# A change to a kernel

A Trainium2 kernel in Tile. Each change is traced through the code before it is run; then its result is given, and at the end why.

## The inputs

From the reference program:

~~~python
D_MODEL = 1024
BATCH = 1
SEQ = 1024
DEPTH = 2
MIX_WIDTH = D_MODEL
CONV_CH = MIX_WIDTH // 2
CONV_WIDTH = 31
SG_CH = MIX_WIDTH - CONV_CH
SG_HEADS = 4
SG_HEAD_DIM = SG_CH // SG_HEADS
SG_CHUNK = 128
IN_AB = 2 * CONV_CH + 2 * SG_CH
DIFF_HEAD_DIM = 64
DIFF_HEADS = D_MODEL // (2 * DIFF_HEAD_DIM)
Q_BLOCK = 128
N_BUCKETS = 32
MAX_DISTANCE = 128
D_FF = 4 * D_MODEL
N_EVEN = (DEPTH + 1) // 2
N_ODD = DEPTH // 2
RMS_EPS = 1e-6
LN_EPS = 1e-5
SUBLN_EPS = 1e-5
kernel_name = "hybrid_conv_gmlp_diffattn_adaln_encoder"
_drawn_inputs = setup_inputs
def setup_inputs(seed: int = 0) -> dict:
    key = jax.random.key(seed)
    ks = iter(jax.random.split(key, 40))
    nrm = lambda shape, s: jax.random.normal(next(ks), shape, jnp.float32) * s
    gain = lambda shape: 1.0 + nrm(shape, 0.02)
    D = D_MODEL
    return {
        "x": nrm((BATCH, SEQ, D), 1.0),
        "c": nrm((BATCH, D), 1.0),
        "mix_norm_g": gain((DEPTH, D)),
        "mix_mod_w": nrm((DEPTH, D, 3 * D), 0.5 * D ** -0.5),
        "mix_mod_b": nrm((DEPTH, 3 * D), 0.02),
        "ab_w_in": nrm((N_EVEN, D, IN_AB), D ** -0.5),
        "conv_w": nrm((N_EVEN, CONV_WIDTH, CONV_CH), CONV_WIDTH ** -0.5),
        "conv_b": nrm((N_EVEN, CONV_CH), 0.02),
        "conv_ln_g": gain((N_EVEN, CONV_CH)),
        "conv_ln_b": nrm((N_EVEN, CONV_CH), 0.02),
        "sg_ln_g": gain((N_EVEN, SG_CH)),
        "sg_ln_b": nrm((N_EVEN, SG_CH), 0.02),
        "sg_w": nrm((N_EVEN, SG_HEADS, SG_CHUNK, SG_CHUNK), SG_CHUNK ** -0.5),
        "sg_b": nrm((N_EVEN, SG_HEADS, SG_CHUNK), 0.02),
        "ab_w_out": nrm((N_EVEN, MIX_WIDTH, D), MIX_WIDTH ** -0.5),
        "attn_w_qkv": nrm((N_ODD, D, 3 * D), D ** -0.5),
        "lam_q1": nrm((N_ODD, DIFF_HEAD_DIM), 0.1),
        "lam_k1": nrm((N_ODD, DIFF_HEAD_DIM), 0.1),
        "lam_q2": nrm((N_ODD, DIFF_HEAD_DIM), 0.1),
        "lam_k2": nrm((N_ODD, DIFF_HEAD_DIM), 0.1),
        "subln_g": gain((N_ODD, 2 * DIFF_HEAD_DIM)),
        "attn_w_out": nrm((N_ODD, D, D), D ** -0.5),
        "rel_bias_table": nrm((N_BUCKETS, DIFF_HEADS), 0.2),
        "mlp_norm_g": gain((DEPTH, D)),
        "mlp_mod_w": nrm((DEPTH, D, 3 * D), 0.5 * D ** -0.5),
        "mlp_mod_b": nrm((DEPTH, 3 * D), 0.02),
        "mlp_w1": nrm((DEPTH, D, D_FF), D ** -0.5),
        "mlp_w2": nrm((DEPTH, D_FF, D), D_FF ** -0.5),
        "final_norm_g": gain((D,)),
    }
def setup_inputs(seed=0):
    import zlib
    import numpy as np
    out = dict(_drawn_inputs(seed))
    spreads = {}
    factors = {'mix_norm_g': 8.0,
     'conv_b': 64.0,
     'conv_ln_g': 64.0,
     'conv_ln_b': 64.0,
     'sg_ln_g': 8.0,
     'sg_ln_b': 8.0,
     'sg_b': 8.0,
     'lam_q1': 3.654,
     'lam_q2': 5.672,
     'lam_k2': 4.53,
     'subln_g': 64.0,
     'rel_bias_table': 28.517,
     'mlp_norm_g': 4.735,
     'final_norm_g': 7.55}
    for name, (base, spread) in spreads.items():
        noise = np.random.default_rng([zlib.crc32(name.encode()), seed]).standard_normal(out[name].shape)
        drawn = base * np.exp(spread * noise) if base else spread * noise
        out[name] = __import__('jax').numpy.asarray(drawn.astype(out[name].dtype))
    for name, factor in factors.items():
        out[name] = (out[name] * factor).astype(out[name].dtype)
    return out
~~~

## The kernel

This version passes the check below. Parts that the changes do not touch are left out, as marked.

~~~python
import math
from contextlib import ExitStack
import numpy as np
import concourse.bass as bass
import concourse.tile as tile
from concourse import mybir
from concourse._compat import with_exitstack
F32 = mybir.dt.float32
F32R = mybir.dt.float32r
AF = mybir.ActivationFunctionType
ALU = mybir.AluOpType
SB = bass.MemoryType.SB
PSUM = bass.MemoryType.PSUM
DRAM = bass.MemoryType.DRAM
P = 128
D = 1024
T = 1024
KT = D // P
C = 512
NC = T // C
H = 8
FF = 4096
NPH = 4
LAM_INIT = 0.8 - 0.6 * math.exp(-0.3)
RMS_EPS = 1e-6
LN_EPS = 1e-5
SUB_EPS = 1e-5
TAPS = 31
PAD = TAPS // 2
DVE_TAPS = 21
V_MIXG, V_MLPG, V_FING = 0, 16, 32
V_MODB = 40
V_CW = V_MODB + 96
V_CB = V_CW + 124
V_CLG, V_CLB = V_CB + 4, V_CB + 8
V_SLG, V_SLB = V_CB + 12, V_CB + 16
V_SUB = V_CB + 20
NV = V_SUB + 1
@with_exitstack
def trunk(ctx: ExitStack, tc: tile.TileContext, t_in, out):
    nc = tc.nc
    dve, act, pool, pe, sp = nc.vector, nc.scalar, nc.gpsimd, nc.tensor, nc.sync
    def f32(ap):
        return ap.bitcast(F32)
    def opened(**kw):
        return tc.tile_pool(reuse_waits="tile", **kw)
    const = ctx.enter_context(tc.tile_pool(name="const", bufs=1))
    dram = ctx.enter_context(tc.tile_pool(name="dram", bufs=1, space=DRAM))
    wp = ctx.enter_context(tc.tile_pool(name="wp", bufs=3))
    hp = ctx.enter_context(tc.tile_pool(name="hp", bufs=1))
    tmp = ctx.enter_context(tc.tile_pool(name="tmp", bufs=1))
    small = ctx.enter_context(tc.tile_pool(name="small", bufs=6))
    NOSYNC = mybir.DependencyInfo(mybir.DependencyClass.NoSync, mybir.DependencyReason.DATA)
    vec = const.tile([P, NV], F32, name="vec")
    mod = const.tile([P, 96], F32, name="mod")
    gA = const.tile([P, 32], F32, name="gA")
    ident = const.tile([P, P], F32, name="ident")
    ones_r = const.tile([P, P], F32R, name="ones_r")
    one = tmp.tile([P, P], F32, name="one", tag="sq", bufs=2)
# ... lines 60 to 62 left out
    eps_r = const.tile([P, 1], F32, name="eps_r")
    eps_l = const.tile([P, 1], F32, name="eps_l")
    pool.memset(eps_r, RMS_EPS)
    pool.memset(eps_l, LN_EPS)
    def load(dst, src):
        sp.dma_start(out=dst, in_=src)
    psb = []
    def bank():
        return psb[-1].tile([P, C], F32, name="ps", tag="mm")
    later = []
    def soon(fn, tiles=2):
        later.append([tiles, fn])
    def tick(n=1):
        for e in later:
            e[0] -= n
        while later and later[0][0] < 0:
            later.pop(0)[1]()
    def prep(src, own=None):
        raw = wp.tile([P, D], F32, name="raw", tag="raw", bufs=3)
        load(raw, src)
        hi = (own or wp).tile([P, D], F32R, name="whi", tag="whi", bufs=1 if own else 3)
        lo = (own or wp).tile([P, D], F32R, name="wlo", tag="wlo", bufs=1 if own else 3)
        act.copy(out=hi, in_=raw)
        pool.tensor_tensor(out=lo, in0=raw, in1=f32(hi), op=ALU.subtract)
        return hi, lo
    class Stream:
        def __init__(self, srcs, ahead=2):
            self.srcs, self.ahead, self.got, self.n = srcs, ahead, {}, 0
        def get(self, i):
            while self.n < min(len(self.srcs), i + 1 + self.ahead):
                self.got[self.n] = prep(self.srcs[self.n])
                self.n += 1
            return self.got[i]
    newest = [None]
    def mm3(ps, wh, wl, ah, al, first, last, resumed=False):
        pe.matmul(ps, wh, ah, start=first, stop=False, skip_group_check=resumed)
        pe.matmul(ps, wh, al, start=False, stop=False, skip_group_check=resumed)
        newest[0] = pe.matmul(ps, wl, ah, start=False, stop=last, skip_group_check=resumed)
    def kcol(k):
        return slice(k * P, (k + 1) * P)
    condp = ExitStack()
    cond = condp.enter_context(tc.tile_pool(name="cond", bufs=1, side="right"))
    cact = cond.tile([P, D], F32, name="cact")
    load(cact, bass.AP(t_in["c"].tensor, t_in["c"].offset, [[0, P], [1, D]]))
    csig = wp.tile([P, D], F32, name="raw", tag="raw", bufs=3)
    act.activation(out=csig, in_=cact, func=AF.Sigmoid)
    dve.tensor_tensor(out=cact, in0=cact, in1=csig, op=ALU.mult)
    def mod_unit(d, n, on_dve, after=None):
        raw = cond.tile([P, D], F32, name="mraw", tag="mraw", bufs=2)
        load(raw, t_in["modw"][d, n])
        acc = mod[:, d * 24 + n:d * 24 + n + 1]
        if on_dve:
            i = dve.tensor_tensor_reduce(out=raw, in0=raw, in1=cact, op0=ALU.mult, op1=ALU.add,
                                         scale=1.0, scalar=0.0, accum_out=acc)
        else:
            i = pool.tensor_tensor(out=raw, in0=raw, in1=cact, op=ALU.mult)
            act.activation(out=raw, in_=raw, func=AF.Copy, accum_out=acc)
        if after is not None:
            tc.add_manual_dep(i.ins, after.ins.name, NOSYNC, reason="in the background")
    G_COL = [V_MIXG, V_MLPG, V_MIXG + 8, V_MLPG + 8]
    def mod_fin(d, n0, n1):
        cols = slice(d * 24 + n0, d * 24 + n1)
        vb = slice(V_MODB + d * 24 + n0, V_MODB + d * 24 + n1)
        dve.tensor_tensor(out=mod[:, cols], in0=mod[:, cols], in1=vec[:, vb], op=ALU.add)
        if 8 <= n0 < 16:
            a, b = n0 - 8, n1 - 8
            dve.scalar_tensor_tensor(out=gA[:, d * 8 + a:d * 8 + b], in0=mod[:, cols], scalar=1.0,
                                     in1=vec[:, G_COL[d] + a:G_COL[d] + b], op0=ALU.add, op1=ALU.mult)
    def shift(d, m):
        return mod[:, d * 24 + m:d * 24 + m + 1]
    def gate(d, m):
        return mod[:, d * 24 + 16 + m:d * 24 + 17 + m]
    def gcol(d, m):
        return gA[:, d * 8 + m:d * 8 + m + 1]
    def vcol(v):
        return vec[:, v:v + 1]
    background = []
    def bg(n=1):
        for _ in range(n):
            if background:
                background.pop(0)()
    def queue_mod(d, groups, after=None):
        for n0 in groups:
            for n in range(n0, n0 + 8):
                on_dve = d != 1 or n % 2 == 0
                background.append(lambda d=d, n=n, on_dve=on_dve: mod_unit(d, n, on_dve, after or newest[0]))
            background.append(lambda d=d, n0=n0: mod_fin(d, n0, n0 + 8))
    def pin(after):
        t = act.preload_act_table_set("natural_log_exp_and_others")
        tc.add_manual_dep(t.ins, after.ins.name, NOSYNC, reason="table load")
        return t
    def rstd_of(ps, n, eps_t, width=C, after=None):
        v = tmp.tile([P, C], F32, name="v", tag="ht", bufs=3)[:, :width]
        dve.tensor_scalar(out=v, in0=ps, scalar1=1.0 / n, scalar2=eps_t, op0=ALU.mult, op1=ALU.add)
        return newton(v, ps, 1.0 / n, eps_t, width, after)
    def newton(v, src, scale, bias, width=C, after=None):
        ln = tmp.tile([P, C], F32, name="ln", tag="ln")[:, :width]
# ... lines 160 to 163 left out
        r = tmp.tile([P, C], F32, name="r", tag="r", bufs=2)[:, :width]
# ... lines 165 to 170 left out
    class Norm:
        def __init__(self, on_pe=False):
            self.on_pe = on_pe
            self.s, self.n, self.rstd, self.last = {}, {}, {}, {}
        def add(self, c, xt, width=C):
            n = self.n[c] = self.n.get(c, 0) + 1
            sq = tmp.tile([P, C], F32, name="sq", tag="sq", bufs=2)[:, :width]
# ... lines 178 to 184 left out
            elif n == 2:
                ss = tmp.tile([P, C], F32, name="ss", tag="ss", bufs=2)[:, :width]
# ... lines 187 to 190 left out
        def fin(self, c, width=C, pinned=False):
            if not self.on_pe:
                ps = bank()[:, :width]
                self.last[c] = pe.matmul(ps, ones, self.s[c], start=True, stop=True)
                self.s[c] = ps
            self.rstd[c] = rstd_of(self.s[c], D, eps_r, width, self.last[c] if pinned else None)
        def h(self, c, m, xt, d):
            t = tmp.tile([P, C], F32, name="ht", tag="ht", bufs=3)
            dve.scalar_tensor_tensor(out=t, in0=xt, scalar=gcol(d, m), in1=self.rstd[c], op0=ALU.mult, op1=ALU.mult)
            if d % 2:
                hf = hp.tile([P, C], F32, name="hf", tag="h", bufs=32)
                act.activation(out=hf, in_=t, func=AF.Identity, bias=shift(d, m))
                return hf
            hh = hp.tile([P, C], F32R, name="hh", tag="h", bufs=32)
            hl = hp.tile([P, C], F32R, name="hl", tag="h", bufs=32)
            if m % 2 and d > 1:
                act.activation(out=t, in_=t, func=AF.Identity, bias=shift(d, m))
                act.copy(out=hh, in_=t)
# ... lines 209 to 213 left out
    def split(out_h, out_l, src, lo_eng=None):
        act.copy(out=out_h, in_=src)
        (lo_eng or dve).tensor_tensor(out=out_l, in0=src, in1=f32(out_h), op=ALU.subtract)
    def open_x():
        st = ExitStack()
        xp = st.enter_context(opened(name="xp", bufs=1, side="right"))
        return st, [[xp.tile([P, C], F32, name=f"x{m}_{c}") for c in range(NC)] for m in range(KT)]
# ... lines 221 to 225 left out
    def upd(ps, d, m, c, xin=None):
        xo = x[m][c]
        dve.scalar_tensor_tensor(out=xo, in0=ps, scalar=gate(d, m), in1=xo if xin is None else xin,
                                 op0=ALU.mult, op1=ALU.add)
    def gemm(ps, w, acts, ks, c, first=True, last=True):
        wh, wl = w
        for k in ks:
            mm3(ps, wh[:, kcol(k)], wl[:, kcol(k)], acts[k][c][0], acts[k][c][1],
                first and k == ks[0], last and k == ks[-1])
    ks8 = list(range(KT))
    def project(get_w, acts, order, d, dn, pinned=False, part=None):
# ... lines 237 to 259 left out
        for g in groups:
            w = [get_w(m) for m in g]
            for c in range(NC):
                if g[0] == 5 and c == 1:
                    for m in range(5):
                        nrm.add(1, x[m][1])
                for m, wm in zip(g, w):
                    tick()
                    ps = bank()
                    gemm(ps, wm, acts, order, c)
# ... lines 270 to 272 left out
                if g[0] == 5:
                    def ready(c=c):
                        nrm.fin(c, pinned=pinned and c == 0)
                        for m in range(KT):
                            hn[m][c] = nrm.h(c, m, x[m][c], dn)
                    soon(ready)
        return hn
    with opened(name="mix", bufs=1) as mp, opened(name="mixps", bufs=8, space=PSUM) as psum:
# ... lines 281 to 287 left out
        def stripes(name):
            return Stream([t_in[name][i] for i in range(4)], ahead=1)
# ... lines 290 to 303 left out
            def part(m, c, kk):
                ws = slice((kk % 2) * C + m * P, (kk % 2) * C + (m + 1) * P)
                mm3(gps[m][c], wh[:, ws], wl[:, ws], h[kk][c][0], h[kk][c][1], kk == 0, kk == KT - 1)
# ... lines 307 to 317 left out
        sgw = mp.tile([P, 512], F32, name="sgw")
        sgb = mp.tile([P, 4, P], F32, name="sgb")
# ... lines 320 to 323 left out
        tb = small.tile([32, H], F32, name="tb", tag="tb", bufs=1)
        load(tb, t_in["tbl"])
        oh = [mp.tile([32, T], F32, name="oh", tag="pr", bufs=2) for _ in range(2)]
# ... lines 327 to 329 left out
        def glu(i, c, pg, pv):
            if c == 0:
                a = mp.tile([P, T + 2 * PAD], F32, name="ap", tag="ap", bufs=4)
                pool.memset(a[:, 0:PAD], 0.0)
                pool.memset(a[:, PAD + T:], 0.0)
                padded.append(a)
            sg = tmp.tile([P, C], F32, name="sg", tag="ht", bufs=3)
            act.activation(out=sg, in_=pg, func=AF.Sigmoid)
            dve.tensor_tensor(out=padded[i][:, PAD + c * C:PAD + (c + 1) * C], in0=pv, in1=sg, op=ALU.mult)
# ... lines 339 to 341 left out
        tsp = dram.tile([H, 2048], F32, name="tsp")
        tsr = [dram.tile([P, 2048], F32, name=f"tsr{j}") for j in range(2)]
        for j in range(4):
# ... lines 345 to 347 left out
            trow = tmp.tile([H, C], F32, name="trow", tag="sq", bufs=2)
            act.activation(out=trow, in_=ps[0:H, :], func=AF.Copy, scale=-1.0)
            load(tsp[:, js], trow)
        lv = tmp.tile([P, 4, 64], F32, name="lv", tag="ss", bufs=2)
        load(lv.rearrange("p a b -> p (a b)"), bass.AP(t_in["lam"].tensor, t_in["lam"].offset, [[0, P], [1, 256]]))
        ls = small.tile([P, 2], F32, name="ls", tag="ls", bufs=1)
        nlam = const.tile([P, 1], F32, name="nlam")
# ... lines 355 to 359 left out
        subg = const.tile([P, 1], F32, name="subg")
# ... lines 361 to 382 left out
        mv = small.tile([P, 8, 2], F32, name="mv", tag="mv", bufs=1)
        vr = small.tile([P, 8], F32, name="vr", tag="vr", bufs=1)
        for t in range(8):
            g = mrp.tile([P, C], F32, name="vg", tag="vg", bufs=8)
            act.activation(out=g, in_=vps[t], func=AF.Gelu)
            st6 = small.tile([P, 6], F32, name="st6", tag="st6", bufs=2)
# ... lines 389 to 393 left out
        vv = small.tile([P, 8], F32, name="vv", tag="vv", bufs=1)
        vt = small.tile([P, 8], F32, name="vt", tag="vt", bufs=1)
# ... lines 396 to 409 left out
        def gating(g):
            for c in range(NC):
                pm = bank()
                for n in range(4):
                    pe.matmul(pm[:, n * P:(n + 1) * P], vg[c * 4 + n][:, g * P:(g + 1) * P],
                              sgw[:, g * P:(g + 1) * P], start=n == 0, stop=n == 3)
                tt = tmp.tile([P, C], F32, name="tt", tag="ht", bufs=3)
                dve.scalar_tensor_tensor(
                    out=tt.rearrange("p (n q) -> p n q", q=P), in0=pm.rearrange("p (n q) -> p n q", q=P),
                    scalar=vcol(V_SLG + g), in1=sgb[:, g:g + 1, :].broadcast_to([P, 4, P]),
                    op0=ALU.mult, op1=ALU.add)
                dve.tensor_tensor(out=zs[g][c], in0=zs[g][c], in1=tt, op=ALU.mult)
        for g in range(4):
            w = wu.get(g)
            us = []
            for c in range(NC):
                pu = bank()
                gemm(pu, w, h, ks8, c)
                u = mrp.tile([P, C], F32, name="u", tag="u", bufs=8)
# ... lines 429 to 436 left out
        def htile():
            return (hp.tile([P, C], F32R, name="zh", tag="h", bufs=32),
                    hp.tile([P, C], F32R, name="zl", tag="h", bufs=32))
# ... lines 440 to 449 left out
        def project_half(half, c, i):
            w = wu.get(4 + 4 * (1 - half) + i)
            for m in (2 * (i % 4), 2 * (i % 4) + 1):
                tick()
                ps = bank()
                for k in range(4):
                    ws = kcol((m % 2) * 4 + k)
                    mm3(ps, w[0][:, ws], w[1][:, ws], *z[4 * half + k][c], k == 0, k == 3)
                upd(ps, 0, m, c)
                if half == 0:
                    nrm.add(c, x[m][c])
# ... lines 461 to 463 left out
        for i in range(4):
            a = padded[i]
            a0 = mp.tile([P, T], F32, name="a0", tag="cv", bufs=6)
            a1 = mp.tile([P, T], F32, name="a1", tag="cv", bufs=6)
            def cw(w):
                return vcol(V_CW + w * 4 + i)
            act.activation(out=a1, in_=a[:, DVE_TAPS:DVE_TAPS + T], func=AF.Copy, scale=cw(DVE_TAPS))
            for w in range(DVE_TAPS + 1, TAPS):
                pr = mp.tile([P, T], F32, name="pr", tag="pr", bufs=2)
                act.activation(out=pr, in_=a[:, w:w + T], func=AF.Copy, scale=cw(w))
                conv_end = pool.tensor_tensor(out=a1, in0=a1, in1=pr, op=ALU.add)
            dve.tensor_scalar(out=a0, in0=a[:, 0:T], scalar1=cw(0), scalar2=vcol(V_CB + i), op0=ALU.mult, op1=ALU.add)
            for w in range(1, DVE_TAPS):
                dve.scalar_tensor_tensor(out=a0, in0=a[:, w:w + T], scalar=cw(w), in1=a0, op0=ALU.mult, op1=ALU.add)
            dve.tensor_tensor(out=a0, in0=a0, in1=a1, op=ALU.add)
            acc.append(a0)
        queue_mod(1, [8, 0], conv_end)
        queue_mod(1, [16])
        bg(18)
        rs = []
        for c in range(NC):
            cs = slice(c * C, (c + 1) * C)
            pmean = bank()
            for i in range(4):
                pe.matmul(pmean, ones, acc[i][:, cs], start=i == 0, stop=i == 3)
            pvar = bank()
            for i in range(4):
                y = acc[i][:, cs]
                dve.scalar_tensor_tensor(out=y, in0=pmean, scalar=-1.0 / 512, in1=y, op0=ALU.mult, op1=ALU.add)
                sq = tmp.tile([P, C], F32, name="sq", tag="sq", bufs=2)
                act.activation(out=sq, in_=y, func=AF.Square)
                last = pe.matmul(pvar, ones, sq, start=i == 0, stop=i == 3)
            rs.append(rstd_of(pvar, 512, eps_l, after=last if c == 0 else None))
        for c in range(NC):
            cs = slice(c * C, (c + 1) * C)
            for i in range(4):
                y = acc[i][:, cs]
                dve.tensor_tensor(out=y, in0=y, in1=rs[c], op=ALU.mult)
                sg = tmp.tile([P, C], F32, name="sg", tag="ht", bufs=3)
                act.activation(out=sg, in_=y, func=AF.Sigmoid, scale=vcol(V_CLG + i), bias=vcol(V_CLB + i))
                dve.tensor_scalar(out=y, in0=y, scalar1=vcol(V_CLG + i), scalar2=vcol(V_CLB + i),
                                  op0=ALU.mult, op1=ALU.add)
                dve.tensor_tensor(out=y, in0=y, in1=sg, op=ALU.mult)
                z[i][c] = htile()
                split(*z[i][c], y)
        for i in range(4):
            for c in range(NC):
                project_half(1, c, i)
        h = [[None] * NC for _ in range(KT)]
        for c, seq in ((0, (0, 1, 2, 3)), (1, (3, 2, 1, 4))):
            for i in seq:
                project_half(0, c, i)
            def ready(c=c):
                nrm.fin(c, pinned=c == 0)
                for m in range(KT):
                    h[m][c] = nrm.h(c, m, x[m][c], 1)
            soon(ready)
    UP = ("X1", "Z", "Y1", "X2", "Y2", "X3", "X4")
    DOWN = ("X1", "Y1", "X2", "Y2", "X3", "Z", "X4")
    LAST_USE = {"Y2": 0, "X3": 2, "X4": 3}
    def mlp(l, d, nxt):
        with opened(name="mlp", bufs=1) as mp, opened(name="mlpps", bufs=4, space=PSUM) as psum:
            psb.append(psum)
            nrm = Norm()
            f = [[hp.tile([P, C], F32, name="f", tag="h", bufs=32) for c in range(NC)] for m in range(KT)]
            tt = [mp.tile([P, C], F32, name=f"t{k}") for k in range(4)]
            raw = {}
            def fetch(g, q):
                if g == 2 * NPH:
                    return
                for u in range(2):
                    if q == 0 or (q, u) == (1, 0):
                        t = wp.tile([P, D], F32, name="raw", tag="raw", bufs=3)
                    else:
                        t = mp.tile([P, D], F32, name="raw", tag=f"raw{q}{u}")
                    load(t, t_in["wm"][l, g, q, u])
                    raw[g, q, u] = t
            def left(g, p, u):
                a11, a12, a21, a22 = (raw[g, q, u] for q in range(4))
                src = {"X1": a11, "Z": a12, "Y1": a21, "X2": a21, "Y2": a11, "X3": a21, "X4": a22}[p]
                eng = pool if g == 0 else dve
                if p == "Y1":
                    eng.tensor_tensor(out=a21, in0=a21, in1=a22, op=ALU.add)
                elif p == "X2":
                    eng.tensor_tensor(out=a21, in0=a21, in1=a11, op=ALU.subtract)
                elif p == "Y2":
                    eng.tensor_tensor(out=a11, in0=a12, in1=a21, op=ALU.subtract)
                elif p == "X3":
                    eng.tensor_tensor(out=a21, in0=a22, in1=a21, op=ALU.subtract)
                hi = wp.tile([P, D], F32R, name="whi", tag="whi", bufs=3)
                lo = wp.tile([P, D], F32R, name="wlo", tag="wlo", bufs=3)
                split(hi, lo, src, pool)
                return hi, lo
            def right(g, p, k, c1):
                b = h if g % 2 == 0 else f
                b11, b12, b21, b22 = b[k][c1], b[k][1 - c1], b[4 + k][c1], b[4 + k][1 - c1]
                t = tt[k] if g % 2 == 0 else b12
                hi = mp.tile([P, C], F32R, name="bhi", tag="b", bufs=12)
                lo = mp.tile([P, C], F32R, name="blo", tag="b", bufs=12)
                src = {"X1": b11, "Z": b21, "Y1": t, "X2": t, "Y2": b22, "X4": t}.get(p)
                if p == "Y1":
                    dve.tensor_tensor(out=t, in0=b12, in1=b11, op=ALU.subtract)
                elif p == "X2":
                    dve.tensor_tensor(out=t, in0=b22, in1=t, op=ALU.subtract)
                elif p == "X3":
                    src = tmp.tile([P, C], F32, name="t3", tag="ht", bufs=3)
                    dve.tensor_tensor(out=src, in0=t, in1=b11, op=ALU.subtract)
                elif p == "X4":
                    dve.tensor_tensor(out=t, in0=b21, in1=t, op=ALU.subtract)
                split(hi, lo, src)
                return hi, lo
            def relu2(t, src):
                dve.scalar_tensor_tensor(out=t, in0=src, scalar=0.0, in1=src, op0=ALU.max, op1=ALU.mult)
            def up_done(p, i, ps):
                (c11, c12), (c21, c22) = f[i], f[4 + i]
                if p in ("X1", "Y1", "X2"):
                    act.copy(out={"X1": c11, "Y1": c22, "X2": c12}[p], in_=ps)
                elif p == "X4":
                    act.activation(out=c21, in_=ps, func=AF.Relu)
                    act.activation(out=c21, in_=c21, func=AF.Square)
                else:
                    t = {"Z": c11, "Y2": c12, "X3": c22}[p]
                    dve.tensor_tensor(out=t, in0=ps, in1=t, op=ALU.add)
                    relu2(t, t)
            def down_done(p, i, ps, c1):
                m = i if p in ("X1", "Z", "X2", "Y2") else 4 + i
                c = c1 if p in ("X1", "Z", "X4") else 1 - c1
                dve.scalar_tensor_tensor(out=x[m][c], in0=ps, scalar=gate(d, m), in1=x[m][c],
                                         op0=ALU.mult, op1=ALU.add)
            steps = [(g, p) for g in range(2 * NPH) for p in (DOWN if g % 2 else UP)]
            def c1_of(g):
                return 1 if g == 2 * NPH - 1 else 0
            for q in range(4):
                fetch(0, q)
            lw = {(0, u): left(0, "X1", u) for u in range(2)}
            rw = {(0, k): right(0, "X1", k, 0) for k in range(4)}
            banks = {}
            for j, (g, p) in enumerate(steps):
                c1 = c1_of(g)
                if j == 1:
                    with tc.high_priority(offset=200):
                        tick(9)
                ahead = steps[j + 1] if j + 1 < len(steps) else None
                def prep_left(u):
                    if ahead:
                        lw[j + 1, u] = left(*ahead, u)
                        if u == 1:
                            gn, pn = ahead
                            if pn in LAST_USE:
                                fetch(gn + 1, LAST_USE[pn])
                            if pn == ("Z" if gn % 2 else "Y2"):
                                fetch(gn + 1, 1)
                def prep_right(k):
                    if ahead:
                        rw[j + 1, k] = right(*ahead, k, c1_of(ahead[0]))
                for u in range(2):
                    tick()
                    pair = (2 * u, 2 * u + 1)
                    if p in ("X1", "Y1", "Z"):
                        for i in pair:
                            banks[p[0], i] = psum.tile([P, C], F32, name="ps", tag="X" if p == "X1" else "mm")
                    for k in range(4):
                        for i in pair:
                            ws = slice((i % 2) * C + k * P, (i % 2) * C + (k + 1) * P)
                            wh, wl = lw[j, u]
                            mm3(banks[p[0], i], wh[:, ws], wl[:, ws], *rw[j, k],
                                k == 0 and p in ("X1", "Y1", "Z"), k == 3, p not in ("X1", "Y1", "Z"))
                        if k == 0:
                            prep_left(u)
                        elif k < 3:
                            prep_right(2 * u + k - 1)
                    for i in pair:
                        if g % 2 == 0:
                            up_done(p, i, banks[p[0], i])
                        else:
                            down_done(p, i, banks[p[0], i], c1)
                            if g == 2 * NPH - 1 and p in ("Y2", "X3", "Z", "X4"):
                                m = i if p in ("Y2", "Z") else 4 + i
                                c = 0 if p in ("Y2", "X3") else 1
                                nrm.add(c, x[m][c])
                if g == 2 * NPH - 1 and p in ("X3", "X4"):
                    soon(lambda c=0 if p == "X3" else 1: nxt(nrm, (c, None)))
                bg(2 if 1 < j < 7 else j > 6)
            if l == 1:
                tick(9)
    queue_mod(2, [8, 0, 16])
    queue_mod(3, [8, 0, 16])
    xsp = dram.tile([KT, NC, P, C], F32, name="xsp")
    def xs(m, sub):
        t = x[m][sub[0]]
        return t if sub[1] is None else t[:, sub[1] * 256:sub[1] * 256 + 256]
    def to_attn(nrm, sub):
        c = sub[0]
        nrm.fin(c)
        if c == 0:
            bg(100)
        for m in range(KT):
            h[m][c] = nrm.h(c, m, x[m][c], 2)
            load(xsp[m, c], x[m][c])
    to_attn.parts = ((0, None), (1, None))
    mlp(0, 1, to_attn)
    osp = dram.tile([H, 2, P, T], F32, name="osp")
    sed = dram.tile([H, NC, 4, P], F32, name="sed")
    ast = ctx.enter_context(ExitStack())
    ap = ast.enter_context(opened(name="at", bufs=1))
    atps = ctx.enter_context(ExitStack())
    psum = atps.enter_context(opened(name="atps", bufs=2, space=PSUM))
    psb.append(psum)
    if True:
        ws = Stream([t_in["wqkv"][m] for hd in range(H) for m in (8 + hd, hd, 16 + hd)], ahead=1)
        SC = -(64 ** -0.5)
        QUOTA = [(2, 5, 0, 0), (2, 5, 0, 0), (2, 3, 0, 0), (2, 4, 0, 0), (2, 3, 0, 0), (2, 4, 0, 0), (2, 3, 0, 0), (2, 4, 0, 0)]
        UNITS = (((0, 0), (1, 0), (2, 0), (0, 1), (1, 1), (2, 1)), ((0, 0), (0, 1), (1, 0), (2, 0), (1, 1), (2, 1)))
        def qkv(hd):
            K = [ap.tile([P, T], F32R, name=f"K{j}", tag="K", bufs=4) for j in range(2)]
            Vh = ap.tile([P, KT, P], F32R, name="Vh", tag="V", bufs=4)
            Vl = ap.tile([P, KT, P], F32R, name="Vl", tag="V", bufs=4)
            Q = [None] * NC
            res = (K, Q, Vh, Vl)
            yield res
            for which, c in UNITS[hd > 0]:
                cs = slice(c * C, (c + 1) * C)
                wh, wl = ws.get(3 * hd + which)
                tick()
                ps = bank()
                for k in range(KT):
                    mm3(ps, wh[:, kcol(k)], wl[:, kcol(k)], h[k][c][0], h[k][c][1], k == 0, k == KT - 1)
                    if k < KT - 1:
                        yield None
                with tc.high_priority(offset=300):
                    if which == 0:
                        act.copy(out=K[0][0:64, cs], in_=ps[0:64])
                        act.copy(out=K[1][64:128, cs], in_=ps[64:128])
                        dve.tensor_tensor(out=K[0][64:128, cs], in0=ps[0:64], in1=f32(K[0][0:64, cs]), op=ALU.subtract)
                        dve.tensor_tensor(out=K[1][0:64, cs], in0=ps[64:128], in1=f32(K[1][64:128, cs]), op=ALU.subtract)
                    elif which == 1:
                        qs = [ap.tile([P, C], F32R, name="Q", tag="Q", bufs=10) for _ in range(4)]
                        Q[c] = qs
                        act.activation(out=qs[0][0:64], in_=ps[0:64], func=AF.Copy, scale=SC)
                        act.activation(out=qs[2][64:128], in_=ps[64:128], func=AF.Copy, scale=SC)
                        dve.scalar_tensor_tensor(out=qs[1][0:64], in0=ps[0:64], scalar=SC, in1=f32(qs[0][0:64]),
                                                 op0=ALU.mult, op1=ALU.subtract)
                        dve.scalar_tensor_tensor(out=qs[3][64:128], in0=ps[64:128], scalar=SC, in1=f32(qs[2][64:128]),
                                                 op0=ALU.mult, op1=ALU.subtract)
                        for q in (0, 1):
                            load(f32(qs[q][64:128]), f32(qs[q][0:64]))
                            load(f32(qs[2 + q][0:64]), f32(qs[2 + q][64:128]))
                    else:
                        vT = tmp.tile([P, C], F32, name="vT", tag="ss", bufs=2)
                        act.copy(out=vT, in_=ps)
                        pt = bank()
                        for n in range(4):
                            pe.transpose(pt[:, n * P:(n + 1) * P], vT[:, n * P:(n + 1) * P], ident)
                        vs = slice(c * 4, c * 4 + 4)
                        split(Vh[:, vs, :].rearrange("p a b -> p (a b)"), Vl[:, vs, :].rearrange("p a b -> p (a b)"), pt)
                yield None
        class Head:
            def __init__(self, hd, K, Q, Vh, Vl):
                self.hd, self.K, self.Q, self.V = hd, K, Q, (Vh, Vl)
                self.B = apr.tile([P, 1920], F32, name="B", tag="B", bufs=2)
                src, rep = tsp[hd:hd + 1, :], tsr[hd % 2]
                load(rep, bass.AP(src.tensor, src.offset, [[0, P], [1, 2048]]))
                load(self.B, bass.AP(rep.tensor, rep.offset + 127, [[2047, P], [1, 1920]]))
            def softmax(self, qb, fill=None, between=0):
                c, qs = qb // 4, slice((qb % 4) * P, (qb % 4 + 1) * P)
                win = self.B[:, 896 - P * qb:896 - P * qb + T]
                E, s = [], small.tile([P, 2], F32, name="s", tag="s")
                for j in range(2):
                    if j and fill:
                        fill(between)
                    S = psum.tile([P, T], F32, name="S", tag="S", bufs=2)
                    for n in range(NC):
                        sl = slice(n * C, (n + 1) * C)
                        pe.matmul(S[:, sl], self.Q[c][2 * j][:, qs], self.K[j][:, sl], start=True, stop=False)
                        pe.matmul(S[:, sl], self.Q[c][2 * j + 1][:, qs], self.K[j][:, sl], start=False, stop=True)
                    L = apr.tile([P, T], F32, name="L", tag="E", bufs=4)
                    mn = small.tile([P, 1], F32, name="mn", tag="mn")
                    dve.tensor_tensor_reduce(out=L, in0=S, in1=win, op0=ALU.add, op1=ALU.min, scale=1.0,
                                             scalar=3e38, accum_out=mn)
                    act.activation(out=L, in_=L, func=AF.Exp, bias=mn, scale=-1.0, accum_out=s[:, j:j + 1])
                    E.append(L)
                if qb % 4 == 0:
                    self.se = small.tile([P, 4], F32, name="se", tag="se", bufs=3)
                r = small.tile([P, 1], F32, name="rs", tag="rs")
                dve.reciprocal(out=r, in_=s[:, 1:2])
                dve.scalar_tensor_tensor(out=r, in0=r, scalar=nlam, in1=s[:, 0:1], op0=ALU.mult, op1=ALU.mult)
                dve.scalar_tensor_tensor(out=E[0], in0=E[1], scalar=r, in1=E[0], op0=ALU.mult, op1=ALU.add)
                dve.scalar_tensor_tensor(out=self.se[:, qb % 4:qb % 4 + 1], in0=s[:, 0:1], scalar=SUB_EPS, in1=s[:, 0:1],
                                         op0=ALU.mult, op1=ALU.mult)
                if qb % 4 == 3:
                    load(sed[self.hd, c].rearrange("n p -> p n"), self.se)
                self.E = E[0]
            def turn(self, qb, E):
                if qb % 2 == 0:
                    self.A = [apr.tile([P, KT, 256], F32R, name="AT", tag=f"AT{i}", bufs=1) for i in range(2)]
                pt = psum.tile([P, KT, P], F32, name="pt", tag="T", bufs=1)
                for k in range(KT):
                    pe.transpose(pt[:, k, :], E[:, kcol(k)], ident)
                us = slice((qb % 2) * P, (qb % 2 + 1) * P)
                split(self.A[0][:, :, us], self.A[1][:, :, us], pt)
            def values(self, qb):
                c, pr = qb // 4, (qb % 4) // 2
                if pr == 0:
                    self.osb = tmp.tile([P, C], F32, name="osb", tag="ss", bufs=2)
                (Vh, Vl), (Ah, Al) = self.V, self.A
                po = bank()
                for k in range(KT):
                    pe.matmul(po[:, 0:256], Vh[:, k, :], Ah[:, k, :], start=k == 0, stop=False)
                    pe.matmul(po[:, 0:256], Vh[:, k, :], Al[:, k, :], start=False, stop=False)
                    pe.matmul(po[:, 0:256], Vl[:, k, :], Ah[:, k, :], start=False, stop=k == KT - 1)
                osb = self.osb
                act.copy(out=osb[:, pr * 256:(pr + 1) * 256], in_=po[:, 0:256])
                if pr == 1:
                    soon(lambda: self.norm(c, osb), 1)
            def norm(self, c, osb):
                hd = self.hd
                sq = tmp.tile([P, C], F32, name="sq", tag="sq", bufs=2)
                act.activation(out=sq, in_=osb, func=AF.Square)
                ps = bank()
                pe.matmul(ps, ones, sq, start=True, stop=True)
                w = tmp.tile([P, C], F32, name="w", tag="sq", bufs=2)
                load(w, bass.AP(sed.tensor, sed[hd, c].offset, [[0, P], [1, C]]))
                v = tmp.tile([P, C], F32, name="v", tag="ht", bufs=3)
                dve.scalar_tensor_tensor(out=v, in0=ps, scalar=1.0 / P, in1=w, op0=ALU.mult, op1=ALU.add)
                r = newton(v, v, 1.0, 0.0)
                dve.scalar_tensor_tensor(out=osb, in0=osb, scalar=subg, in1=r, op0=ALU.mult, op1=ALU.mult)
                if hd == H - 1:
                    o[hd][c] = (hp.tile([P, C], F32R, name="oh", tag="h", bufs=32),
                                hp.tile([P, C], F32R, name="ol", tag="h", bufs=32))
                    split(*o[hd][c], osb)
                else:
                    oh = tmp.tile([P, C], F32R, name="oh", tag="ht", bufs=3)
                    ol = tmp.tile([P, C], F32R, name="ol", tag="ht", bufs=3)
                    split(oh, ol, osb, pool)
                    load(osp[hd, 0][:, c * C:(c + 1) * C], f32(oh))
                    load(osp[hd, 1][:, c * C:(c + 1) * C], f32(ol))
        o = [[None] * NC for _ in range(H)]
        mid = []
        def early():
            yield None
            tick(9)
            for hd in range(H - 1):
                for c in range(NC):
                    th = hp.tile([P, C], F32R, name="th", tag="h", bufs=32)
                    tl = hp.tile([P, C], F32R, name="tl", tag="h", bufs=32)
                    load(f32(th), osp[hd, 0][:, c * C:(c + 1) * C])
                    load(f32(tl), osp[hd, 1][:, c * C:(c + 1) * C])
                    o[hd][c] = (th, tl)
            for m in range(4):
                t = ap.tile([P, T], F32, name="xm", tag="K" if m < 2 else "V", bufs=4)
                for c in range(NC):
                    load(t[:, c * C:(c + 1) * C], xsp[m, c])
                mid.append([t[:, 0:C], t[:, C:T]])
            for m in range(4):
                w = wo.get(m)
                for c in range(NC):
                    ps = bank()
                    for k in ks8[:-1]:
                        gemm(ps, w, o, [k], c, k == 0, k == KT - 2)
                        if k < KT - 2:
                            yield None
                    dve.scalar_tensor_tensor(out=mid[m][c], in0=ps, scalar=gate(2, m), in1=mid[m][c],
                                             op0=ALU.mult, op1=ALU.add)
                    yield None
        wo = Stream([t_in["wo1"][m] for m in range(KT)], ahead=0)
        gen = qkv(0)
        cur = next(gen)
        for _ in gen:
            pass
        tick(9)
        xst.close()
        condp.close()
        atr = ctx.enter_context(ExitStack())
        apr = atr.enter_context(opened(name="atr", bufs=1, side="right"))
        head = Head(0, *cur)
        head.softmax(0)
        for hd in range(H):
            last = hd + 1 == H
            gen = early() if last else qkv(hd + 1)
            nxt = next(gen)
            prev = None
            def fill(n):
                for _ in range(n):
                    next(gen, None)
            for qb in range(8):
                E = head.E
                n = QUOTA[qb]
                if qb < 7:
                    head.softmax(qb + 1, fill, n[0])
                elif not last:
                    new = Head(hd + 1, *nxt)
                    new.softmax(0, fill, n[0])
                fill(n[1])
                if prev is not None:
                    tick()
                    head.values(prev)
                    prev = None
                fill(n[2] + last)
                head.turn(qb, E)
                fill(n[3])
                if qb % 2:
                    prev = qb
            for _ in gen:
                pass
            tick()
            head.values(prev)
            head = new
        tick(9)
    atr.close()
    atps.close()
    xst, x = open_x()
    for c in range(NC):
        for m in range(4, KT):
            load(x[m][c], xsp[m, c])
    with opened(name="wops", bufs=8, space=PSUM) as psum:
        psb.append(psum)
        raw = wp.tile([P, 4, P], F32, name="raw", tag="raw", bufs=3)
        for m in range(4):
            load(raw[:, m, :], t_in["wo1"][m][:, kcol(KT - 1)])
        w7h = wp.tile([P, 4 * P], F32R, name="whi", tag="whi", bufs=3)
        w7l = wp.tile([P, 4 * P], F32R, name="wlo", tag="wlo", bufs=3)
        split(w7h, w7l, raw.rearrange("p a b -> p (a b)"), pool)
        h = project(wo.get, o, ks8, 2, 3, part=(mid, (w7h, w7l)))
    ast.close()
    def to_out(nrm, sub):
        c, half = sub
        key, w = (c, C) if half is None else (sub, 256)
        nrm.fin(key, w)
        t0 = c * C + (half or 0) * 256
        for m in range(KT):
            o = xs(m, sub)
            dve.scalar_tensor_tensor(out=o, in0=o, scalar=vcol(V_FING + m), in1=nrm.rstd[key],
                                     op0=ALU.mult, op1=ALU.mult)
            load(out[m][:, t0:t0 + w], o)
    to_out.parts = ((0, None), (1, 0), (1, 1))
    mlp(1, 3, to_out)
    xst.close()
def _units(w):
    k, m = w.shape
    return w.reshape(k // 1024, 8, P, m // P, P).transpose(3, 0, 2, 1, 4).reshape(m // P, k // 1024, P, 1024)
def _cols(v):
    return v.reshape(-1, P).T
def _stripes(w):
    return w.reshape(4, 2, P, 512).transpose(0, 2, 1, 3).reshape(4, P, 1024)
def _onehot():
    r = np.arange(-(T - 1), T)
    n = np.abs(r)
    big = 7 + sum((n >= t).astype(int) for t in (8, 12, 16, 23, 32, 46, 64, 91))
    b = np.where(r > 0, 16, 0) + np.where(n < 8, n, np.minimum(big, 15))
    o = np.zeros((32, 2048), np.float32)
    o[b, np.arange(2 * T - 1)] = 1.0
    return o
def _layout(i):
    a = {k: np.asarray(v) for k, v in i.items()}
    cw = a["conv_w"][0]
    vec = [_cols(a["mix_norm_g"]), _cols(a["mlp_norm_g"]), _cols(a["final_norm_g"])]
    for l in range(2):
        vec += [_cols(a["mix_mod_b"][l]), _cols(a["mlp_mod_b"][l])]
    vec += [_cols(cw.reshape(-1)), _cols(a["conv_b"][0]), _cols(a["conv_ln_g"][0]), _cols(a["conv_ln_b"][0]),
            _cols(a["sg_ln_g"][0]), _cols(a["sg_ln_b"][0]), _cols(a["subln_g"][0])]
    w_in = a["ab_w_in"][0]
    mods = [a["mix_mod_w"][0], a["mlp_mod_w"][0], a["mix_mod_w"][1], a["mlp_mod_w"][1]]
    w1 = a["mlp_w1"].reshape(2, 2, 4, P, NPH, 2, 2, 2, P)
    w2 = a["mlp_w2"].reshape(2, NPH, 2, 4, P, 2, 2, 2, P)
    wm = np.stack([w1.transpose(0, 4, 5, 1, 6, 3, 7, 2, 8), w2.transpose(0, 1, 5, 2, 6, 4, 7, 3, 8)], axis=2)
    wo0 = a["ab_w_out"][0].reshape(2, 4, P, 4, 2, P)
    return {
        "xT": a["x"][0].T.reshape(KT, P, T),
        "c": a["c"],
        "modw": np.stack([m.T.reshape(24, P, D) for m in mods]),
        "vec": np.concatenate(vec, axis=1),
        "wa": _units(w_in[:, :1536])[:, 0],
        "wg": _stripes(np.concatenate([w_in[:, 512:640], w_in[:, :128], w_in[:, 640:768], w_in[:, 128:256]], axis=1)),
        "wv": _stripes(w_in[:, 1536:]),
        "wo0": wo0.transpose(0, 3, 2, 4, 1, 5).reshape(8, P, 1024),
        "wqkv": _units(a["attn_w_qkv"][0])[:, 0],
        "wo1": _units(a["attn_w_out"][0])[:, 0],
        "wm": wm.reshape(2, 2 * NPH, 4, 2, P, 1024),
        "sgw": a["sg_w"][0].transpose(2, 0, 1).reshape(P, 512),
        "sgb": a["sg_b"][0].reshape(1, 512),
        "lam": np.concatenate([a["lam_q1"], a["lam_k1"], a["lam_q2"], a["lam_k2"]], axis=0).reshape(1, 256),
        "tbl": a["rel_bias_table"],
        "onehot": _onehot(),
        "ident": np.eye(P, dtype=np.float32),
    }
def kernel(**inputs):
    import concourse.bacc as _bacc
    from concourse.bass_utils import run_bass_kernel_spmd as _run
    nc = _bacc.Bacc("TRN2", target_bir_lowering=False, num_devices=1, dynamic_dma_scratch_size=1024)
    arrays, t_in = {}, {}
    for name, v in _layout(inputs).items():
        v = np.ascontiguousarray(v)
        arrays["in_" + name] = v
        t_in[name] = nc.dram_tensor("in_" + name, v.shape, mybir.dt.from_np(v.dtype), kind="ExternalInput").ap()
    out = nc.dram_tensor("out_T", (KT, P, T), F32, kind="ExternalOutput").ap()
    with tile.TileContext(nc, schedule_with_timeline_sim=True) as tc:
        trunk(tc, t_in, out)
    r = _run(nc, [arrays], core_ids=[0])
    got = r.results[0]["out_T"]
    return np.ascontiguousarray(got.reshape(D, T).T).reshape(1, T, D)
~~~

## The check

Each version is built for the chip and then run in the instruction-level simulator with its race detector on. The run must end, and the outputs must be finite and agree with the reference within bounds. A version can fail by a data race, a semaphore race, a deadlock, NaN or inf, wrong values, a read of memory that it has not written, or a refusal by the build. The simulator fills memory that was never written with NaN and refuses most reads of bytes that still belong to an earlier tile. Tile gives a tile its slot at its first write; tiles of one tag take their slots in the order in which the code first writes them, while other ready work may be reordered; a deadlock over slots is found when the kernel is built. The race detector takes semaphore waits and drains, with what follows from them, as order. Queue order serves between TensorE's matmuls and transposes, except in the row-tile case below; on another engine it does not order a compute instruction's write after an earlier compute instruction's read, whatever the distance. It also counts as data races, when nothing orders them, two engines on one PSUM bank and 32-partition quadrant, reads included; two matmuls from different row tiles of one tiling mode into one bank and quadrant; and two Pool instructions in which different Q7 cores both read or both write the same 16 partitions, the cores being counted from each operand's start partition. A wait on an engine's compute instruction covers its earlier compute instructions. Most reads of SBUF or PSUM bytes last written under another tensor's name are refused, padding included.

## Change 1, to the kernel above

~~~diff
--- before.py
+++ after.py
@@ -672,7 +672,7 @@
     if True:
         ws = Stream([t_in["wqkv"][m] for hd in range(H) for m in (8 + hd, hd, 16 + hd)], ahead=1)
         SC = -(64 ** -0.5)
-        QUOTA = [(2, 5, 0, 0), (2, 5, 0, 0), (2, 3, 0, 0), (2, 4, 0, 0), (2, 3, 0, 0), (2, 4, 0, 0), (2, 3, 0, 0), (2, 4, 0, 0)]
+        QUOTA = [(2, 3, 0, 0), (2, 4, 0, 0), (2, 3, 0, 0), (2, 4, 0, 0), (2, 3, 0, 0), (2, 4, 0, 0), (2, 3, 0, 0), (2, 4, 0, 0)]
         UNITS = (((0, 0), (1, 0), (2, 0), (0, 1), (1, 1), (2, 1)), ((0, 0), (0, 1), (1, 0), (2, 0), (1, 1), (2, 1)))
         def qkv(hd):
             K = [ap.tile([P, T], F32R, name=f"K{j}", tag="K", bufs=4) for j in range(2)]
@@ -801,14 +801,15 @@
         mid = []
         def early():
             yield None
-            tick(9)
-            for hd in range(H - 1):
-                for c in range(NC):
-                    th = hp.tile([P, C], F32R, name="th", tag="h", bufs=32)
-                    tl = hp.tile([P, C], F32R, name="tl", tag="h", bufs=32)
-                    load(f32(th), osp[hd, 0][:, c * C:(c + 1) * C])
-                    load(f32(tl), osp[hd, 1][:, c * C:(c + 1) * C])
-                    o[hd][c] = (th, tl)
+            def fetch(hd, c):
+                th = hp.tile([P, C], F32R, name="th", tag="h", bufs=32)
+                tl = hp.tile([P, C], F32R, name="tl", tag="h", bufs=32)
+                load(f32(th), osp[hd, 0][:, c * C:(c + 1) * C])
+                load(f32(tl), osp[hd, 1][:, c * C:(c + 1) * C])
+                o[hd][c] = (th, tl)
+            for c in range(NC):
+                for hd in range(H - 2):
+                    fetch(hd, c)
             for m in range(4):
                 t = ap.tile([P, T], F32, name="xm", tag="K" if m < 2 else "V", bufs=4)
                 for c in range(NC):
@@ -819,6 +820,8 @@
                 for c in range(NC):
                     ps = bank()
                     for k in ks8[:-1]:
+                        if m == 0 and k == KT - 2:
+                            fetch(k, c)
                         gemm(ps, w, o, [k], c, k == 0, k == KT - 2)
                         if k < KT - 2:
                             yield None
@@ -837,11 +840,11 @@
         apr = atr.enter_context(opened(name="atr", bufs=1, side="right"))
         head = Head(0, *cur)
         head.softmax(0)
+        prev = None
         for hd in range(H):
             last = hd + 1 == H
             gen = early() if last else qkv(hd + 1)
             nxt = next(gen)
-            prev = None
             def fill(n):
                 for _ in range(n):
                     next(gen, None)
@@ -856,18 +859,18 @@
                 fill(n[1])
                 if prev is not None:
                     tick()
-                    head.values(prev)
+                    prev[0].values(prev[1])
                     prev = None
                 fill(n[2] + last)
                 head.turn(qb, E)
                 fill(n[3])
                 if qb % 2:
-                    prev = qb
+                    prev = head, qb
             for _ in gen:
                 pass
-            tick()
-            head.values(prev)
             head = new
+        tick()
+        prev[0].values(prev[1])
         tick(9)
     atr.close()
     atps.close()
~~~

### Trace

1. The hunks in order.
- `QUOTA`: rows 0 and 1 go from (2,5,0,0) to (2,3,0,0) and (2,4,0,0). This shifts when the generator writes tags "K", "Q", "V" and "mm".
- `early()`: the initial `tick(9)` goes. Loads of `osp` now cover heads 0 to 5 at the start (tag "h", 24 tiles).
- In the `early()` matmul loop, `fetch(k, c)` at m=0, k=6 loads head 6.
- `prev = None` moves ahead of the `hd` loop.
- `prev` becomes a pair (head, qb). The `tick()` and `values` for qb=7 leave the end of each head and run in the next head's qb=0, or after the last head. They touch "AT0"/"AT1", "V", "mm", "ss".

2. QUOTA sums. Old: 7+7+5+6+5+6+5+6=47; new: 5+6+5+6+5+6+5+6=44. `qkv` needs 48 calls after the first `next` (6 units, 8 calls each). The remaining 4 run in `for _ in gen`. Are K and Q ready for `new.softmax(0, ...)` in qb=7? The count there is 38. Units (0,0), (0,1), (1,0) finish at calls 8, 16 and 24, so K and Q[0] are written. Q[1] is written at call 40, between the two S passes, and is first needed at the next head's qb=3 (`softmax(4)`). This closes.

3. Q slots, bufs=10. Call 24 falls in qb=4 (22 before, 2 between the passes). The new Q[0] takes two free slots and two of the old Q[0], last read by `softmax(3)` in qb=2. Call 40 takes two slots of the old Q[1], last read by `softmax(7)` in qb=6. Each last read is earlier in the code, so no slot waits on later work.

4. Deferred values, middle head hd. In qb=0 the order is `softmax(1, ...)`, `fill(3)`, `prev[0].values(prev[1])`, then `head.turn(0, E)`. Does `turn` overwrite A before `values` reads it? `self.A` belongs to the old Head object, and the new "AT0"/"AT1" tiles (bufs=1) are first written in `turn`, after the reads. V of head hd+1 is first written at call 32 (qb=5), and it takes the slots of V(hd-1), whose last read is now at call count 5 of this loop. Both orders hold.

5. "ss" slots, bufs=2. osb(hd-1,1) is normed after two ticks past its push at count 5: call 9 gives 0, and the qb=2 tick gives -1 and runs `norm`. osb(hd,0) is allocated after that tick, inside `values`. osb(hd,0) itself is pushed at qb=4 (count 27), ticked at call 33 and run at the qb=6 tick. vT at call 32 uses the second slot. At call 48 only osb(hd,1) and vT are live. This closes.

6. Slots of tag "V" in loop 7. The first call of `early` writes the xm tiles m=2,3 with tag "V". The four slots hold V6h, V6l, V7h, V7l, and V6 is still to be read by the deferred `values` of head 6, which comes after `fill(2)` and `fill(3)` in the code. Is there a cycle? The xm loads wait for that `values`. It needs V6, A of head 6, and a bank from "mm" (bufs=2). The only "mm" tile of `early` ahead of it is ps of m=0, c=0 (calls 1 to 5 are k=0 to 4). Its matmuls need `wo` tiles and o[0..4], not xm. Its drain needs `mid[0][0]` in tag "K", where K6 was last read in loop 6. So po takes the second bank, `values` can run, V6 is released and the loads follow. The `wo.get(0)` load stands behind the xm loads in code, but it is ready work of another tag and may be moved ahead. No dependence closes a cycle.

7. "h" slots, bufs=32. Attention h holds 8·2·2=32 tiles, last read by `qkv(7)`, finished in loop 6. The o tiles number 24 for heads 0 to 5, 4 for head 6 and 4 for head 7, in total 32. This fits.

8. Who writes `osp[hd]` before `fetch` reads it? For heads 0 to 5: the latest is `norm` of (5, c=1). `values` of head 5, qb=7 runs in loop 6, qb=0; call 9 of `qkv(7)` and the qb=2 tick run the norm in loop 6. The read is in loop 7. For (6, c=0): `values(3)` is pushed in loop 6, qb=4, and its norm runs at the qb=6 tick. The read is at call 7 of loop 7. Both are written first.

9. For (6, c=1): `values` of head 6, qb=7 runs in loop 7, qb=0, after that step's `tick()`, and appends [1, norm]. `tick` runs an entry only when its count is below 0, so two ticks are needed. What ticks exist in loop 7? `early` has none, since its `tick(9)` is removed and `gemm`, `bank` and `wo.get` call none. Only `if prev is not None: tick()` remains. At qb=1 prev is None; at qb=2 the count becomes 0; at qb=3 prev is None; at qb=4 the count becomes -1 and `norm` runs, issuing `load(osp[hd, 0][:, c * C:(c + 1) * C], f32(oh))`.

10. When is `fetch(6, 1)`? The first `next(gen)` stops at the initial `yield None`. For m=0, c=0, calls 1 to 6 end at k=0 to 5, and call 7 covers k=6 and the update. For c=1, calls 8 to 13 cover k=0 to 5, and call 14 runs `fetch(6, 1)`. Loop 7 uses `fill(n[2] + last)`, one extra call per qb: qb=0 makes 2+3+1=6, qb=1 makes 2+4+1=7, total 13. Call 14 is the first in the fill between the two passes of `softmax(3)` in qb=2, before even that qb's tick.

11. So the read of `osp[6, 0][:, 512:1024]` and `osp[6, 1][:, 512:1024]` stands in the code two qb steps ahead of their only write. Could another write cover those bytes? `osp` is one DRAM tile `[H, 2, P, T]`, and `norm` with hd=6, c=1 is the sole writer of that part. Could dependency tracking repair the order? It follows code order: a read before a write makes the later store wait for the load, which fixes the wrong order. The load therefore fetches bytes never written, and th and tl of o[6][1] feed the k=6 matmul of m=0, c=1 at once, then m=1 to 3 and `project`.

12. Remaining place: the end. `head = new` after loop 7 leaves head 7, since `new` was last set in loop 6. `prev` is (head 7, 7); the final `tick()` runs norm (7, 0), then `values`, then `tick(9)` runs norm (7, 1). o[7] is complete before `project`.

13. Weighing. The certain fault is `fetch(6, 1)` at call 14 in qb=2 against the store in qb=4; it does not depend on the schedule. The "V" slot wait of step 6 is a possible deadlock only if ready loads could not pass it. The forecast is a read of never-written DRAM. Its fill is NaN, so the same fault might instead be reported as NaN.

Verdict before the run: it reads memory that it has not written, or goes out of bounds (chance of passing: 4 in 100).

### Result

The version produced NaN or inf.

~~~text
NonfiniteError: osp_7732 has 65536 nan elements, 100%
~~~

## Trying a fix

Steps 9 to 11 found this fault. The 65536 nan elements of `osp` are one 128 by 512 block, as `fetch(6, 1)` reads at call 14, before the `norm` of head 6, `c` = 1 has stored it. The repair must run that pending `norm` before the fetch.

~~~diff
--- before.py
+++ after.py
@@ -822,4 +822,6 @@
                     for k in ks8[:-1]:
                         if m == 0 and k == KT - 2:
+                            if c == 1:
+                                tick(9)
                             fetch(k, c)
                         gemm(ps, w, o, [k], c, k == 0, k == KT - 2)
~~~

The `norm` is queued after call 5, so `tick(9)` at call 14 finds it alone in `later`, and both stores precede the loads in code. The open `ps` holds one "mm" bank; `norm` takes the other once `po` or the first `ps` is drained, and its inputs need nothing from the new fetch. The "ss" slot is freed earlier than before. The remaining risk is a slot cycle or a fault in the unverified tail of head 7; both look unlikely. Chance of passing: 88 in 100.

The patched version passed the check.

The run confirms that the patched version builds, ends and agrees with the reference; it was not run on a chip. The patch cures the fault: `norm` of head 6, `c` = 1 now precedes its `fetch`. It keeps the deferred `values`, but moves this `norm` between the two passes of `softmax(3)` and leaves little code between its stores and the `k` = 6 matmul. A flush at call 7 would also put the stores before the load in the code, since `values` has queued the `norm` by then.

## Why change 1 failed

Tile's dependencies follow code order, as step 11 says: a load that stands before the only store of its bytes is not made to wait for that store. Before the change, `head.values(prev)` at the head's end queued the last `norm`, and the `tick(9)` at the start of `early` issued its stores before any load of `osp`. A chip would load old DRAM bytes instead of head 6's output for `c` = 1 and so be harmed; this was not run.

The trace in hindsight. Steps 9 to 11 decided it and hold. The run reported the fault as NaN, which step 13 named only as the alternative to an unwritten-read report.

These counts were recounted and hold: quota sums 47 and 44, 48 generator calls, 13 calls before qb=2, ticks 1 to 0 to -1 at qb=2 and qb=4, and 24 + 4 + 4 = 32 "h" tiles.

Step 6 found no cycle over the "V" slots, but step 13 kept a deadlock as possible, resting on how ready loads are reordered. The patched version keeps the same `xm` tiles and deferred `values`, and it built and ran, so that doubt is settled for this build.

To carry over. When a change postpones a producer that stores through a `soon` queue, moves its reader forward or removes a flush between them, count ticks and generator calls to see that each slice's store is issued in the code before its load. Check the last slice separately.
